# A change to a kernel

A Trainium2 kernel in raw Bass. Each change is traced through the code before it is run; then its result is given, and at the end why.

## The inputs

From the reference program:

~~~python
D_MODEL = 1024
BATCH = 1
SEQ = 256
DEPTH = 1
CHUNK = 64
Q_BLOCK = 2 * CHUNK
HEAD_DIM = 64
CONV_CH = 256
CONV_W = 3
SB_HEADS = 6
FOX_HEADS = 6
SB_DIM = SB_HEADS * HEAD_DIM
FOX_DIM = FOX_HEADS * HEAD_DIM
D_MIX = CONV_CH + SB_DIM + FOX_DIM
D_IN = 3 * CONV_CH + 3 * SB_DIM + 3 * FOX_DIM + FOX_HEADS
N_MOD = 6
N_EXPERTS = 32
TOP_K = 4
D_EXPERT = D_MODEL
SWIGLU_ALPHA = 1.702
SWIGLU_LIMIT = 7.0
EPS = 1e-6
DEPTH_2 = 2
MIX_WIDTH = D_MODEL
A_HEADS = 4
A_HEAD_DIM = MIX_WIDTH // 2 // A_HEADS
A_WIDTH = A_HEADS * A_HEAD_DIM
B_HEADS = 4
B_HEAD_DIM = MIX_WIDTH // 2 // B_HEADS
B_WIDTH = B_HEADS * B_HEAD_DIM
IN_AB = A_WIDTH + 2 * B_WIDTH
CONV_WIDTH = 31
POOL_WINDOWS = (2, 4, 8, 16)
C_GROUPS = len(POOL_WINDOWS)
C_GROUP_DIM = D_MODEL // C_GROUPS
D_FF = int(math.ceil((8 * D_MODEL / 3) / 256) * 256)
N_EVEN = (DEPTH_2 + 1) // 2
N_ODD = DEPTH_2 // 2
RMS_EPS = 1e-6
LN_EPS = 1e-5
_drawn_inputs = setup_inputs
def setup_inputs(seed=0):
    out = dict(first_inputs(seed))
    for name, value in second_inputs(seed + 1).items():
        if name != "x":
            out[name + "_2"] = value
    return out
def setup_inputs(seed=0):
    import zlib
    import numpy as np
    out = dict(_drawn_inputs(seed))
    spreads = {}
    factors = {'sb_q_g': 5.083,
     'sb_k_g': 5.719,
     'fox_q_g': 5.285,
     'fox_k_g': 4.293,
     'router_b': 2.956,
     'b_mlp1': 23.988,
     'b_mlp2': 30.008,
     'conv_b_2': 4.16,
     'conv_ln_b_2': 7.661}
    for name, (base, spread) in spreads.items():
        noise = np.random.default_rng([zlib.crc32(name.encode()), seed]).standard_normal(out[name].shape)
        drawn = base * np.exp(spread * noise) if base else spread * noise
        out[name] = __import__('jax').numpy.asarray(drawn.astype(out[name].dtype))
    for name, factor in factors.items():
        out[name] = (out[name] * factor).astype(out[name].dtype)
    return out
~~~

## The kernel

This version passes the check below. Parts that the changes do not touch are left out, as marked.

~~~python
from contextlib import ExitStack
import numpy as np
import concourse.bass as bass
from concourse import mybir
F32 = mybir.dt.float32
F32R = mybir.dt.float32r
I32 = mybir.dt.int32
ALU = mybir.AluOpType
ACT = mybir.ActivationFunctionType
AX = mybir.AxisListType.X
NRING = 16
SCRATCH = 4096
UNIT = 2048
# ... lines 14 to 17 left out
NFF = 22
BIG = 1.0e30
C_IE, C_T1, C_T2, C_MS, C_CM, C_ONE, C_IOTA, C_END = 0, 384, 512, 640, 768, 1152, 1280, 1408
ROWS = ["norm1_g", "norm2_g", "out_norm_g", "mix0", "mix1", "ffn0", "ffn1"]
RID = {n: i for i, n in enumerate(ROWS)}
GAIN = {"mix0": "mix0", "ffn0": "ffn0", "ffn1": "ffn1"}
CB, CC, CU, SQ, SK, SV, FQ, FK, FV, FL = 0, 256, 512, 768, 1152, 1536, 1920, 2304, 2688, 3072
IN_COLS = [SQ, SK, FV, FQ, FK, SV]
IN_WIDE = [384, 384, 390, 384, 384, 384, 384, 384]
IN_BANKS = [(0, 1), (4, 5), (2, 6), (0, 1), (2, 0), (1, 2), (0, 1), (2, 0)]
PIECES = [(b, kp) for kps in ((0, 1), (2, 3)) for b in range(3) for kp in kps]
PIECES += [(b, kp) for b in range(3, 8) for kp in range(4)]
AT_PIECE = {bk: n for n, bk in enumerate(PIECES)}
# ... lines 31 to 37 stand in the diff
    t = np.zeros((128, C_END), np.float32)
    t[:, C_IE:C_IE + 384] = (np.arange(384)[None, :] == p + 128)
    t[:, C_T1:C_T1 + 128] = (p <= c)
# ... lines 41 to 48 left out
def dft_tables():
    def cs(n, scale):
        k = (np.arange(n)[:, None] * np.arange(n)[None, :]) % n
        a = 2.0 * np.pi * k / n
        return np.cos(a) * scale, np.sin(a) * scale
# ... lines 54 to 67 left out
        lo = np.clip(pos - w // 2, 0, 256)
        hi = np.clip(pos - w // 2 + w, 0, 256)
# ... lines 70 to 79 left out
    def tick(self, name=None):
        self.n += 1
        if name is not None:
            self.counts[name] = (self.key, self.n)
        return self.sem, 1
# ... lines 85 to 89 left out
LOADS = ["c", "const", "const2", "cumr", "x", "rows", "ab", "fb", "rb", "cw", "cwr", "vr", "gq", "rw", "ab2", "b1", "b2", "ps", "final", "out", "again"]
# ... lines 91 to 94 left out
def front_order():
    order = [("modA", k) for k in range(4)] + [("in", 0, 0), ("in", 1, 0), ("modB", 0), ("modB", 1), ("in", 2, 0)]
    order += [("modB", 2), ("modB", 3), ("in", 0, 1), ("in", 1, 1)]
    units = [(2, 1)] + [(b, hf) for b in range(3, 8) for hf in range(2)]
    for n, mods in enumerate(((0,), (1,), (2, 3), (4, 5), (6, 7))):
        order += [("ada", 1, k) for k in mods] + [("in", *units[n])]
    return order + [("in", *u) for u in units[5:]]
def bank_before(b, t):
    users = [(c, s) for c in range(8) for s in range(2) if IN_BANKS[c][s] == IN_BANKS[b][t] and c < b]
    return users[-1] if users else None
# ... lines 105 to 111 stand in the diff
        order += [("w1", e, k) for k in (2, 4, 6)]
        if e + 1 < NEXP:
            order += [("w1", e + 1, 0)]
        order += [("w2", e, k) for k in w2_order(e)]
    post = len(order)
    order += [("abc", c) for c in AB] + [("abr", kk) for kk in range(2)] + [("dft",), ("fm",)]
    order += [("outab", kk) for kk in range(4)]
    for l in range(2):
        if l:
            order += [("pool",), ("pmap",)]
        order += [(w, l, j) for j in range(NFF // 2) for w in ("gate", "up")]
        order += [("down", l, kk) for kk in range(NFF // 2)]
    units, uses, prior, at = {}, [0] * NRING, [None] * NRING, 0
    slots = list(range(8))
    for n, name in enumerate(order):
# ... lines 127 to 136 left out
        before = [prior[s]]
# ... lines 138 to 146 left out
def build(nc, I, out, counts, counting):
    with ExitStack() as ctx:
# ... lines 149 to 154 left out
        at_arena = at_ring + NRING * UNIT * 4
        def rounded(name, at, n):
            return nc.alloc_sbuf_tensor_at(name, [128, n], F32R, offset=at)[:, :]
        PS = ctx.enter_context(nc.psum_tensor("ps", [128, 8, 512], F32))
        PF = PS[:, :, :].rearrange("p b n -> p (b n)")
        sig = {f"{e}_{s}": Signal(f"{e}_{s}", sem(f"s_{e}_{s}"), counts)
               for e in ("pe", "dve", "act") for s in STAGES}
        sig["pe_w1b"] = Signal("pe_w1b", sem("s_pe_w1b"), counts)
        sig["pe_w2b"] = Signal("pe_w2b", sem("s_pe_w2b"), counts)
        sig["pool_front"] = Signal("pool_front", sem("s_pool_front"), counts)
        s_slot = [sem(f"s_slot{i}") for i in range(NRING)]
        s_load = {n: sem(f"s_load_{n}") for n in LOADS}
        def done(name):
            if counting and name not in counts:
                return sig["pe_ada"].sem, 1
            key, n = counts[name]
            return sig[key].sem, n
# ... lines 172 to 175 left out
        def landed(name):
            s, n, _ = units[held(name)[0]]
# ... lines 178 to 193 left out
        CT = lambda a, n=128, p0=0, p1=128: v1(o_c + a, n, p0, p1)
        ident = CT(C_IE + 128)
# ... lines 196 to 223 left out
        o_P = al(6144)
        o_rows = o_P
        PJ = v1(o_P, 6144).rearrange("p (t n) -> p t n", t=2)
# ... lines 227 to 239 left out
        Y = v1(o_ws, 2048).rearrange("p (t n) -> p t n", t=2)
# ... lines 241 to 266 left out
        MODS = [(0, PS[:, 0, 16:24].rearrange("p (c q) -> p q c", q=2)), (2, PS[:, 3, 0:8].rearrange("p (c q) -> p q c", q=2))]
        at_tail = at_ring + 8 * UNIT * 4
        hTH, hTL = (rounded(f"ht{n}", at_tail + 8192 * n, 2048).rearrange("p (k t) -> p k t", k=8) for n in range(2))
        in_bufs = [tuple(rounded(f"wp{q}{n}", at_tail + 16384 + 6272 * q + 3136 * n, 784) for n in range(2))
                   for q in range(5)]
        assert 16384 + 5 * 6272 <= 6 * UNIT * 4
        def in_view(b, t):
            if b < 6:
                return PJ[:, t, IN_COLS[b]:IN_COLS[b] + 384]
            return PJ[:, t, 0:768].rearrange("p (s c) -> p s c", s=3)[:, :, 128 * (b - 6):128 * (b - 6) + 128]
# ... lines 277 to 279 left out
        vw = [[PJ[:, :, c:c + 128] for c in (CU + 128 * g, o, o + 128)] for g, o in enumerate((FK, SK))]
        hr = [v1(o_s1 + 16 + kind * 24, 24) for kind in range(2)]
        mxs, sms = ([v1(o_s1 + o, 8), v1(o_s1 + o + 8, 4)] for o in (216, 228))
        gr = v1(o_s1 + 80, 32).rearrange("p (t g) -> p t g", t=2)
        segs = [(CB, 4, 0), (SQ, 6, 4), (FQ, 6, 10)]
# ... lines 285 to 291 stand in the diff
        o_rw = o_qk + 2048
        rw = v1(o_rw, 256).rearrange("p (k n) -> p k n", k=8)
# ... lines 294 to 318 left out
        HH, HL = (rounded_at(n, o, 2048).rearrange("p (t n) -> p t n", t=2)
# ... lines 320 to 331 left out
        LIN, GLU, SIG = [v1(o_mr, 512), v1(o_mr + 512, 512)], v1(o_mr + 1024, 512), v1(o_qk + 2048, 512)
# ... lines 333 to 397 left out
        rb = [rq[:, 4 + i:5 + i] for i in range(2)]
# ... lines 399 to 406 left out
        def gk(name):
            return lambda k: gcol[:, k, RID[name]:RID[name] + 1]
        def piece(st, n):
# ... lines 410 to 416 stand in the diff
                l = int(st[-1])
# ... lines 418 to 424 stand in the diff
                hi, lo = (w[:, 0:c].rearrange("p (k n) -> p k n", k=2) for w in (hi, lo))
            elif name[0] in ("abc", "gate", "up"):
                src = rows_of(name, 8)[:, :, m * 128:(m + 1) * 128]
                hi, lo = (w.rearrange("p (k n) -> p k n", k=8) for w in (hi, lo))
            elif name[0] == "abr":
                src = rows_of(name, 4)[:, 2 * m:2 * m + 2, :]
                hi, lo = (w.rearrange("p (k n) -> p k n", k=2) for w in (hi, lo))
            else:
                src = rows_of(name, 2)[:, m, :]
            return src, hi, lo, name, len(bufs)
        def emptied(name):
            kind = name[0]
# ... lines 437 to 443 stand in the diff
                    "up": lambda: (f"ffn{name[1]}", 4 * name[2] + 3),
                    "down": lambda: (f"ffn{name[1]}", 2 * NFF + 2 * name[2] + 1),
# ... lines 446 to 456 left out
        def mm3(pe, o, lh, ll, rh, rl, first, last):
            pe.matmul(o, lh, rh, start=first, stop=False)
            pe.matmul(o, lh, rl, start=False, stop=False)
            return pe.matmul(o, ll, rh, start=False, stop=last)
# ... lines 461 to 466 left out
        def _(pe):
# ... lines 468 to 475 left out
            def turn(src, m, bank, name):
                for k in (2 * m, 2 * m + 1):
                    for i in range(2):
                        o = (k % 2) * 256 + i * 128
                        t = pe.transpose(PS[:, bank, o:o + 128], src(i, k), ident)
                t.then_inc(*P.tick((name, m)))
# ... lines 482 to 494 left out
            def mod_turned(h):
                b, v = MODS[h]
                o = 3 * h, 16 - 16 * h
                pe.wait_ge(*done(f"mod {'AB'[h]}"))
# ... lines 499 to 501 left out
                t.then_inc(*P.tick(f"mod {'AB'[h]} turned"))
# ... lines 503 to 529 left out
            def project(*pieces):
                for n in pieces:
                    b, kp = PIECES[n]
                    w = IN_WIDE[b]
                    _, hi, lo, _, _ = piece("in", n)
# ... lines 535 to 638 left out
            def fx_w(g):
# ... lines 640 to 642 left out
                for t in range(2):
                    pe.wait_ge(*done(("land", 2, t)))
                weigh(g, 3 + 3 * g, FV, blocks, "fo")
            def conv(g):
                pe.wait_ge(*done(("vw", g)))
                pe.wait_ge(*done(("conv out", 0) if g else ("land", 6, 1)))
# ... lines 649 to 655 left out
                t.then_inc(*P.tick(("conv", g)))
# ... lines 657 to 699 left out
            conv(0)
# ... lines 701 to 703 left out
            conv(1)
# ... lines 705 to 707 left out
            def ada_half(name, k, bank):
                u = rows_of((name, k), 2)
                pe.wait_ge(*landed((name, k)))
                for q in range(2):
                    for c in range(2):
                        p = 64 * q + 32 * c
# ... lines 714 to 755 stand in the diff
            for i in range(2):
                out_tile(7, i, 0).then_inc(*P.tick(("attended", i, 0)))
            out_tile(6, 0, 1)
            out_tile(7, 0, 1).then_inc(*P.tick(("attended", 0, 1)))
            both = S_[:, :, 0].bitcast(F32)
            pe.wait_ge(*done("mod 2"))
# ... lines 762 to 765 left out
            t.then_inc(*P.tick("scale2 turned"))
            out_tile(6, 1, 1)
            out_tile(7, 1, 1).then_inc(*P.tick(("attended", 1, 1)))
            P = sig["pe_route"]
# ... lines 770 to 785 left out
            pe.wait_ge(s_load["rb"], 16)
# ... lines 787 to 799 left out
            pe.wait_ge(*done("parts kept"))
            pe.wait_ge(*done("cB"))
# ... lines 802 to 809 stand in the diff
            pe.matmul(PS[:, 2, 32:64], CT(C_T1), gt[:, 1, :], start=False, stop=True).then_inc(*P.tick("places"))
            pe.wait_ge(*done(("lgt", 1)))
# ... lines 812 to 814 left out
            for i in range(2):
                t = pe.transpose(PS[0:32, 2, i * 128:(i + 1) * 128], posm[:, i, :], ident)
            t.then_inc(*P.tick("pos turned"))
            P, P2 = sig["pe_moe"], sig["pe_moe2"]
            W1B, W2B = sig["pe_w1b"], sig["pe_w2b"]
            def gather(b, kk, bank):
                for k in (2 * kk, 2 * kk + 1):
# ... lines 822 to 825 left out
                t.then_inc(*P.tick(("gathered", b, kk)))
# ... lines 827 to 1204 left out
            for n in range(8):
                c = 2 * AB[n // 2] + n % 2
                _, hi, lo, _, _ = piece("ab", n)
# ... lines 1208 to 1216 left out
            for u in range(4):
                _, hi, lo, _, _ = piece("ab", 8 + u)
# ... lines 1219 to 1329 left out
            def ffn(l, then):
                st, gu = f"ffn{l}", 4 - 4 * l
                turned(st, 1)
                for j in range(NFF // 2):
                    bg, bu = [(gu, gu + 1), (gu + 2, gu + 3)][j % 2]
                    for bank in (bg, bu):
                        for m in range(2):
                            n = 4 * j + 2 * (bank == bu) + m
                            _, hi, lo, _, _ = piece(st, n)
# ... lines 1339 to 1347 left out
                def down(k, i, ns):
                    _, hi, lo, _, _ = piece(st, 2 * NFF + k)
# ... lines 1350 to 1402 left out
        def _(dve):
            V = sig["dve_ada"]
            def lo(st, n):
                src, h, l, _, _ = piece(st, n)
                dve.wait_ge(*done((st, "hi", n)))
                dve.tensor_tensor(l, src, h.bitcast(F32), ALU.subtract).then_inc(*V.tick((st, "lo", n)))
            def mod_done(b, bank):
                last = {"A": ("modA", 3), "B": ("modB", 3), 1: ("ada", 1, 7), 2: ("scale2", 3), 3: ("gate2", 3)}
                at = {"A": 0, "B": 2, 1: 1, 2: 2, 3: 0}[b]
                dve.wait_ge(*done(last[b]))
                dve.tensor_tensor(modr[:, at, :], PS[:, bank, :], modr[:, at, :], ALU.add).then_inc(*V.tick(f"mod {b}"))
            def a1s1(h):
                v, ks = MODS[h][1], slice(4 * h, 4 * h + 4)
# ... lines 1416 to 1445 left out
            dve.tensor_tensor(S_, halves[:, :, 0, :], halves[:, :, 1, :], ALU.add).then_inc(*V.tick("S"))
# ... lines 1447 to 1471 left out
            def land(b):
# ... lines 1473 to 1476 left out
                dve.tensor_copy(in_view(b, 1), in_psum(b, 1)).then_inc(*V.tick(("land", b, 1)))
# ... lines 1478 to 1486 left out
            def head_norm(kind, c0):
                seg, r = PJ[:, :, c0:c0 + 768], hr[kind]
# ... lines 1489 to 1571 left out
            def fo_kept(g):
# ... lines 1573 to 1575 left out
                for i in range(2):
                    rb = sms[g][:, (1 - i) * n:(2 - i) * n].rearrange("p (h o) -> p h o", o=1).to_broadcast([128, n, 64])
# ... lines 1578 to 1590 left out
            def y_sum(name, src, g0, n):
                dve.wait_ge(*done(("y squares", name)))
                dve.tensor_reduce(gr[:, :, g0:g0 + n], src.rearrange("p t (h d) -> p t h d", d=64), AX, ALU.add).then_inc(
                    *V.tick(("y sums", name)))
            def y_rec(part, g0, n):
                g = gr[:, :, g0:g0 + n]
                dve.wait_ge(*done(("y roots", part)))
                dve.reciprocal(g, g).then_inc(*V.tick(("y rec", part)))
            def y_norm(part, c0, n, g0):
                dve.wait_ge(*done(("y rec", part)))
                for g in range(2):
                    dve.wait_ge(*done(("fo", g)))
                for i in range(2):
                    rb = gr[:, i, g0:g0 + n].rearrange("p (g o) -> p g o", o=1).to_broadcast([128, n, 64])
                    dve.tensor_tensor(Y[:, i, g0 * 64:(g0 + n) * 64].rearrange("p (g d) -> p g d", d=64),
                                      PJ[:, i, c0:c0 + n * 64].rearrange("p (g d) -> p g d", d=64), rb,
                                      ALU.mult).then_inc(*V.tick("Y"))
# ... lines 1608 to 1645 left out
            dve.tensor_tensor(parts[:, 0:128], ident, CT(C_IOTA), ALU.mult).then_inc(*V.tick())
# ... lines 1647 to 1669 left out
            land(5)
# ... lines 1671 to 1678 left out
            land(6)
            los(30)
            conv_in(0)
            los(31)
            so_kept(0)
# ... lines 1684 to 1719 stand in the diff
                xs = X[:, i, ns * 512:(ns + 1) * 512]
                if n == 3:
                    for h in range(2):
                        dve.wait_ge(*done(("sq", "n2", h)))
                        dve.tensor_scalar(rb[h], sqs[h][0], 1.0 / 1024, 1e-6, ALU.mult, ALU.add).then_inc(
                            *V.tick(("rb", "n2", h)))
                    dve.wait_ge(*done("scale2 turned"))
# ... lines 1727 to 1740 left out
            dve.reciprocal(rr[0], rr[0]).then_inc(*V.tick(("rec", "n2", 0)))
# ... lines 1742 to 1746 left out
            dve.tensor_tensor(Jc, ident[0:32, 0:32], PS[0:32, 1, 100:101].to_broadcast([32, 32]), ALU.mult).then_inc(
                *V.tick("Jc"))
            dve.wait_ge(*done(("sd", "n2", 1)))
            dve.reciprocal(rr[1], rr[1]).then_inc(*V.tick(("rec", "n2", 1)))
            dve.wait_ge(*done("slot1"))
            dve.wait_ge(*done("parts"))
            dve.tensor_copy(parts, PS[:, 0, 0:256]).then_inc(*V.tick("parts kept"))
            dve.wait_ge(*done("shifts"))
            dve.tensor_copy(cB, PS[:, 1, 64:96]).then_inc(*V.tick("cB"))
            def h_rest(i, c0, c1):
                dve.wait_ge(*done(("HH", i)))
                for c in range(2):
                    dve.scalar_tensor_tensor(out=apart(HL[:, i, :], c0, c1)[:, :, c, :], in0=pairs(X[:, i, :], c0, c1)[:, :, c, :],
                                             scalar=rr[i], in1=apart(HH[:, i, :].bitcast(F32), c0, c1)[:, :, c, :],
                                             op0=ALU.mult, op1=ALU.subtract).then_inc(*V.tick(("HL", i)))
# ... lines 1762 to 1764 left out
            for i in range(2):
                dve.wait_ge(*done(("rec", "n2", i)))
# ... lines 1767 to 1783 left out
            dve.tensor_tensor(ce, ce, ngt.rearrange("p (t o) -> p t o", o=1).to_broadcast([128, 2, 32]), ALU.add).then_inc(
# ... lines 1785 to 1812 left out
            dve.tensor_tensor(ex, ex, gt, ALU.mult).then_inc(*V.tick("kept"))
            dve.wait_ge(*done("kept"))
            dve.tensor_reduce(nmx[:, 2:4], ex, AX, ALU.add).then_inc(*V.tick("ex sum"))
            dve.wait_ge(*done("ex sum"))
            dve.reciprocal(nmx[:, 2:4], nmx[:, 2:4]).then_inc(*V.tick("ex rec"))
# ... lines 1818 to 1823 stand in the diff
                    dve.tensor_scalar(XGT[0][:, k, :], PS[:, 4 + kk, (k % 2) * 256:(k % 2) * 256 + 256], a2[:, k:k + 1],
                                      sh2[:, k:k + 1], ALU.mult, ALU.add).then_inc(
                        *V.tick(("xgt", 0, kk) if k % 2 else None))
            V, V2 = sig["dve_moe"], sig["dve_moe2"]
            def sgt(Q, k, o, after, name):
                dve.wait_ge(*done(after))
# ... lines 1830 to 1832 left out
            def gates_kept(b):
                dve.wait_ge(*done(("slot gates", b)))
                dve.tensor_copy(gsl[:, 4 * b:4 * b + 4], PS[:, 3, 256:260]).then_inc(*V.tick(("gates kept", b)))
            def acc(tick, b, i, after, name):
                dve.wait_ge(*done(after))
                x = X[:, i, :].rearrange("p (g n) -> p g n", g=2)
                dve.tensor_tensor(x, PS[:, b:b + 2, :], x, ALU.add).then_inc(*tick(name))
            def glu(Q, s, b, nb, gs, after, n_in, n_hid, n_sig, n_out, o=0, turn=0):
                c = slice(o, o + 256 * nb)
                L, G = LIN[s][:, c], GLU[:, c]
# ... lines 1843 to 1848 left out
                dve.wait_ge(*done(after))
# ... lines 1850 to 1852 left out
                dve.scalar_tensor_tensor(out=L, in0=L, scalar=1.0, in1=G, op0=ALU.add, op1=ALU.mult).then_inc(
# ... lines 1854 to 1858 left out
            def ob(tick, s, bank, after, n_f, n_h, n_l):
                dve.wait_ge(*done(after))
                dve.tensor_tensor(OBF, PS[:, bank, :], G2R, ALU.mult).then_inc(*tick(n_f))
                dve.wait_ge(*done(n_h))
                dve.tensor_tensor(OBL[s], OBF, OBH[s].bitcast(F32), ALU.subtract).then_inc(*tick(n_l))
# ... lines 1864 to 1874 left out
            def xgt2(Q, x, nz, after, name):
                dve.wait_ge(*done(after))
# ... lines 1877 to 1882 left out
            def second(e):
                picks2(V2, e, CAP, MORE, ("picks2", e))
                dve.wait_ge(*done(("gathered2", e)))
                dve.tensor_copy(GLU, PS[:, 5, :]).then_inc(*V2.tick(("gathered2 kept", e)))
                sgt(V2, 3 + e % 2, CAP, ("slot gate2", e), ("sgt2", e))
                dve.tensor_copy(gsl2[:, e % 2:e % 2 + 1], PS[:, 3, 260:261]).then_inc(*V2.tick(("gate2 kept", e)))
# ... lines 1889 to 1899 left out
            for e in range(NEXP):
# ... lines 1901 to 1939 left out
                if more:
                    glu(V, 0, b0, 2, gsl[:, e:e + 1], ("w1", e, 7), ("glu in", e), ("hid", e), ("sigmoid", e), ("glu", e),
                        turn=4)
# ... lines 1943 to 2004 left out
            def scale(l, i):
# ... lines 2006 to 2010 left out
                dve.tensor_scalar(rb[i], sqs[i][0], 1.0 / 1024, 1e-6, ALU.mult, ALU.add).then_inc(*V.tick(("rb", l, i)))
# ... lines 2012 to 2205 left out
        def _(act):
            S = sig["act_ada"]
            def hi(st, n):
                src, h, _, name, nb = piece(st, n)
                act.wait_ge(*landed(name))
                if n >= nb:
                    act.wait_ge(*done((st, "used", n - nb)))
                act.activation(h, src, ACT.Copy).then_inc(*S.tick((st, "hi", n)))
# ... lines 2214 to 2238 left out
            def land(b):
# ... lines 2240 to 2256 left out
            def head_turn(kind):
                act.wait_ge(*done("g8"))
                act.wait_ge(*done("KZ zeroed" if kind else "QZ zeroed"))
                for c in range(2 + 2 * kind):
                    act.wait_ge(*done(("heads turned", kind, c // 2)))
                    for j in range(2):
                        p, o = 64 * j, c % 2 * 256
                        act.activation((KZ if c >= 3 else QZ)[p:p + 64, 2 * (c % 3) + j, :],
                                       PS[p:p + 64, 3 + c // 2, o:o + 256], ACT.Copy,
                                       scale=gq[2 * kind + (c >= 3)][p:p + 64, :]).then_inc(*S.tick(("qk act", kind)))
# ... lines 2267 to 2301 left out
            def fx_kept(g):
                act.wait_ge(*done(("ft", g)))
                act.wait_ge(*done(("so", g)))
                act.activation(FET[g], Z[g], ACT.Copy).then_inc(*S.tick(("fb", g)))
# ... lines 2306 to 2311 left out
            def y_root(part, g0, n):
                act.wait_ge(*done(("y sums", part)))
                act.activation(gr[:, :, g0:g0 + n], gr[:, :, g0:g0 + n], ACT.Sqrt, scale=1.0 / 64, bias=eps).then_inc(
                    *S.tick(("y roots", part)))
# ... lines 2316 to 2354 left out
            land(5)
# ... lines 2356 to 2361 left out
            land(6)
            fx_exp(0)
            y_square("sb", part(SV), part(SQ), ("so kept", 0), ("so kept", 1))
# ... lines 2365 to 2388 stand in the diff
                act.activation(G1B[:, hf * 512:(hf + 1) * 512], PS[:, 6 + hf, :], ACT.Copy).then_inc(*S.tick(("G1B", hf)))
            for n in range(6, 8):
                hi("out", n)
            act.wait_ge(s_load["b1"], 64)
            act.wait_ge(*done(("out", "used", 5)))
            act.activation(B1S, B1raw, ACT.Copy).then_inc(*S.tick("B1H"))
            S = sig["act_route"]
            def square2(i, ns):
# ... lines 2397 to 2400 left out
                if ns:
                    act.wait_ge(*S.now())
                    act.wait_ge(*done(("rb", "n2", i)))
                    act.activation(rr[i], sqs[i][1], ACT.Sqrt, scale=1.0 / 1024, bias=rb[i]).then_inc(
# ... lines 2405 to 2410 left out
            for k in range(4):
                act.wait_ge(*done(("x turned", k // 2)))
                act.activation(H2T[:, k, :], PS[:, 4 + k // 2, (k % 2) * 256:(k % 2) * 256 + 256], ACT.Copy,
                               scale=a2[:, k:k + 1]).then_inc(*S.tick(("h2T", k)))
            square2(1, 1)
            for i in range(2):
                act.wait_ge(*done(("rec", "n2", i)))
                for c in range(2):
                    act.activation(apart(HH[:, i, :], 0, 1024)[:, :, c, :], pairs(X[:, i, :], 0, 1024)[:, :, c, :], ACT.Copy,
                                   scale=rr[i]).then_inc(*S.tick(("HH", i)))
# ... lines 2421 to 2423 left out
            def xgt(b, kk, bank):
                act.wait_ge(*done(("gathered", b, kk)))
                for k in (2 * kk, 2 * kk + 1):
                    act.activation(XGT[b % 2][:, k, :], PS[:, bank, (k % 2) * 256:(k % 2) * 256 + 256], ACT.Identity,
                                   scale=a2[:, k:k + 1], bias=sh2[:, k:k + 1]).then_inc(
                        *S.tick(("xgt", b, kk) if k % 2 else None))
            def bias_rows(Q, e, name):
                act.activation(SB1[e % 2], S_[:, :, e:e + 1].to_broadcast([128, 2, 64]), ACT.Copy).then_inc(*Q.tick(name))
# ... lines 2432 to 2435 left out
            act.wait_ge(*done("gate2"))
            act.activation(G2R, PS[:, 6, :], ACT.Copy).then_inc(*S.tick("G2R"))
            S, S2 = sig["act_moe"], sig["act_moe2"]
            SM = S
            def sigmoid(Q, after, name, n=512):
                act.wait_ge(*done(after))
                act.activation(SIG[:, 0:n], GLU[:, 0:n], ACT.Sigmoid, scale=1.702).then_inc(*Q.tick(name))
            def at_(Q, s, after, name):
                act.wait_ge(*done(after))
                act.activation(AT[s], PS[:, 2, :], ACT.Copy).then_inc(*Q.tick(name))
            def obh(tick, s, after, name):
                act.wait_ge(*done(after))
                act.activation(OBH[s], OBF, ACT.Copy).then_inc(*tick(name))
            def rest(e, tick, tick2):
                n0 = S2.n if e < NEXP - 1 else n2
                with act.If(here > CAP):
                    act.wait_ge(*done(("a turned2", e)))
                    act.activation(AT[1][:, 0:256], PS[:, 2, 0:256], ACT.Copy).then_inc(*tick2(("at2", e)))
# ... lines 2454 to 2534 left out
            def high(l, i, qs):
                for q, b, ks in turns(l, i):
                    if q in qs:
                        act.wait_ge(*done(("n turned", l, i, q)))
                        for k in ks:
                            t = act.activation(HTH[:, k, 128 * i:128 * i + 128], turn_at(b, k, l, i), ACT.Copy,
                                               scale=gk(GAIN[l])(k))
# ... lines 2542 to 2704 left out
            act.activation(OUT[:, 1, 512:1024], OUT[:, 1, 512:1024], ACT.Copy, scale=rr[1]).then_inc(*S.tick(("out", 1, 1)))
        @block.gpsimd
        def _(pool):
            G = sig["pool_front"]
# ... lines 2709 to 2714 left out
            pool.wait_ge(*done("mod zeroed"))
# ... lines 2716 to 2730 left out
            pool.memset(v1(o_hT, 1536), 0.0).then_inc(*G.tick("KZ blank"))
            pool.wait_ge(*done("mod A turned"))
            pool.memset(modr[:, 0, :], 0.0).then_inc(*G.tick("mod 0 zeroed"))
            pool.wait_ge(*done("mod B turned"))
            pool.memset(modr[:, 2, :], 0.0).then_inc(*G.tick("mod 2 zeroed"))
            pool.wait_ge(*done("mod 0 zeroed"))
            pool.wait_ge(*done("mod 2 zeroed"))
# ... lines 2738 to 2740 left out
            pool.wait_ge(*G.now())
            pool.memset(KZ[64:66, 0:6:2, :], 1.0).then_inc(*G.tick())
            pool.memset(KZ[0:2, 1:6:2, :], 1.0).then_inc(*G.tick("KZ zeroed"))
# ... lines 2744 to 2749 left out
            pool.memset(QZ[64:66, 0:6:2, :], 1.0).then_inc(*G.tick())
            pool.memset(QZ[0:2, 1:6:2, :], 1.0).then_inc(*G.tick("QZ ones"))
# ... lines 2752 to 2754 left out
            def strict(g, after, name):
                n = 128 * len(HEADS[g])
                d = SL[g][:, n:3 * n].rearrange("p (b n) -> p b n", n=128)
                pool.wait_ge(*done(after))
                pool.tensor_tensor(d, d, CT(C_MS).rearrange("p (b n) -> p b n", b=1).to_broadcast(
                    [128, 2 * len(HEADS[g]), 128]), ALU.mult).then_inc(*G.tick(name))
            def tapped(g):
                pool.wait_ge(*done(("conv in", g)))
                pool.wait_ge(*done("cwb"))
                pool.wait_ge(*done(("heads turned", 1, 2)))
                for w in range(3):
                    pool.tensor_tensor(vw[g][w], PJ[:, :, CC + 128 * g:CC + 128 * g + 128],
                                       cwb[:, w:w + 1, 128 * g:128 * g + 128].to_broadcast([128, 2, 128]),
                                       ALU.mult).then_inc(*G.tick(("vw", g)))
# ... lines 2769 to 2771 left out
            pool.dma_start(rw.rearrange("p (m c) n -> p m (c n)", c=2),
                           I["router_w"][0].rearrange("(m p c) n -> p m (c n)", p=128, c=2)).then_inc(s_load["rw"], 16)
            for g in range(2):
# ... lines 2775 to 2791 stand in the diff
            for g in range(2):
                small("b2", B2[64 * g:64 * g + 32, :], I["b_mlp2"][0][:, 512 * g:512 * g + 512])
            pool.wait_ge(*done("B1H"))
            for g in range(2):
                p0 = 32 + 64 * g
                pool.tensor_tensor(B1S[p0:p0 + 32, :], B1raw[p0:p0 + 32, :], B1S[p0:p0 + 32, :].bitcast(F32),
                                   ALU.subtract).then_inc(*G.tick("B1S"))
            pool.wait_ge(*done(("HH", 1)))
            upper = v1(o_P + 2048, 512)
            pool.wait_ge(*done(("x1", 1, 1)))
            pool.wait_ge(*done(("rec", "n2", 1)))
            pool.wait_ge(*done("B1S"))
            pool.tensor_tensor(upper, X[:, 1, 512:1024], rr[1].to_broadcast([128, 512]), ALU.mult).then_inc(
                *G.tick("upper scaled"))
            pool.wait_ge(*done("upper scaled"))
            pool.wait_ge(*done(("HH", 1)))
            for c in range(2):
                pool.tensor_tensor(apart(HL[:, 1, :], 512, 1024)[:, :, c, :], pairs(upper, 0, 512)[:, :, c, :],
                                   apart(HH[:, 1, :].bitcast(F32), 512, 1024)[:, :, c, :], ALU.subtract).then_inc(
                    *G.tick("HL upper"))
            pool.wait_ge(*done(("HTL", "mix0", 1, 1)))
            pool.memset(v1(o_f + 1024, 4 * UP), 0.0).then_inc(*G.tick("u zeroed"))
            for h in range(2):
                for w in range(1, NPT):
# ... lines 2816 to 2820 left out
                    pool.tensor_tensor(pair(PC, h), pair(PC, h), tap_buf(h, w), ALU.add).then_inc(*G.tick(("tapped", h, w)))
# ... lines 2822 to 2826 left out
            for g in range(4):
                for c in range(2):
                    pool.tensor_scalar(pm[:, g, c, :], pm[:, g, c, :], gk("mix1")(2 * g + c), None, ALU.mult).then_inc(
                        *G.tick())
            pool.wait_ge(*G.now())
# ... lines 2832 to 2838 left out
        def _(sp):
            def fill(name, view, src):
                s, _, before = units[name]
# ... lines 2842 to 2862 left out
            def mod_half(part, k):
                for c in range(2):
                    rows = I["w_ada"][0][256 * k + 128 * c:256 * k + 128 * c + 128, 0:2048]
                    fill((part, k), lambda u: u[:, 1024 * c:1024 * c + 1024].rearrange("p (q n) -> p q n", q=2),
                         rows.rearrange("p (q h n) -> p h q n", q=2, h=2)[:, "AB".index(part[-1]), :, :])
# ... lines 2868 to 2870 left out
            for name in front_order():
                if name[0] in ("modA", "modB"):
                    mod_half(*name)
                else:
                    (w_in if name[0] == "in" else ada)(*name[1:])
                if name == ("in", 0, 1):
# ... lines 2877 to 2883 stand in the diff
                fill_rows(("gate2", k), I["w_ada"][0], k * 256, 2, 5120, 1024)
            def w1_rows(e, k):
                return I["w_mlp1"][0, e][k * 128:k * 128 + 256, :].rearrange("(p c) n -> p (c n)", c=2)
            def w1(e, ks):
                for k in ks:
# ... lines 2889 to 2936 left out
            for hf in range(2):
                c = slice(512 * hf, 512 * hf + 512)
                sp.wait_ge(*done(("out", 1, hf)))
# ... lines 2940 to 2955 left out
    arrays.update(const=constants(), dft=dft_tables(), pool=pool_tables())
# ... lines 2957 to 2962 left out
~~~

## The check

Each version is built for the chip and then run in the instruction-level simulator with its race detector on. The run must end, and the outputs must be finite and agree with the reference within bounds. A version can fail by a data race, a semaphore race, a deadlock, NaN or inf, wrong values, a read of memory that it has not written, or a refusal by the build. The simulator fills memory that was never written with NaN and refuses most reads of bytes that still belong to an earlier tile.

## Change 1, to the kernel above

~~~diff
--- before.py
+++ after.py
@@ -31,7 +31,11 @@
 HEADS = [range(4), range(4, 6)]
 AB = (0, 2, 1, 3)
 NPT = 13
-YB = (3, 6, 7, 5)
+YB = (5, 6, 7, 4)
+OUT_K = (2, 3, 4, 5, 0, 1, 6, 7)
+OUT_KK = (1, 2, 0, 3)
+YL_AT = (0, 6, 2, 5, 1, 3, 4, 7)
+Y_PARTS = {"sb": (2, 3), "fox": (4, 5, 6, 7), "conv": (0, 1)}
 def constants():
     p = np.arange(128)[:, None]
     c = np.arange(128)[None, :]
@@ -105,7 +109,7 @@
 def ring_order():
     order = front_order()
     first = len(order)
-    order += [("scale2", k) for k in range(4)] + [("out", kk) for kk in range(4)] + [("gate2", k) for k in range(4)]
+    order += [("scale2", k) for k in range(4)] + [("out", kk) for kk in OUT_KK] + [("gate2", k) for k in range(4)]
     experts = len(order)
     order += [("w1", 0, 0)]
     for e in range(NEXP):
@@ -285,7 +289,9 @@
         G1B = v1(o_P, 1024)
         XT = v1(o_P + 1024, 2048).rearrange("p (b n) -> p b n", b=4)
         yH = rounded("yh", at_arena + 4 * o_hT, 2048).rearrange("p (k t) -> p k t", k=8)
-        yL = rounded("yl", at_arena + 4 * (o_P + 4096), 2048).rearrange("p (k t) -> p k t", k=8)
+        yL_all = rounded("yl", at_arena + 4 * (o_P + 4096), 2048).rearrange("p (k t) -> p k t", k=8)
+        def yL(k):
+            return yL_all[:, YL_AT[k], :]
         out_bufs = [tuple(rounded(f"wo{q}{n}", at_arena + 4 * (at + 1024 * n), 1024) for n in range(2))
                     for q, at in enumerate((o_qk, o_ws + 2048, o_ws))]
         H2T = T2k.rearrange("p t n -> p (t n)").rearrange("p (k t) -> p k t", k=8)
@@ -410,7 +416,7 @@
             if st == "in":
                 name, bufs = ("in", PIECES[n][0], PIECES[n][1] // 2), in_bufs
             elif st == "out":
-                name, bufs = ("out", n // 2), out_bufs
+                name, bufs = ("out", OUT_K[n] // 2), out_bufs
             elif st == "ab":
                 name, bufs = ("abc", AB[n // 2]) if n < 8 else ("abr", n // 2 - 4), ab_bufs
             else:
@@ -418,7 +424,7 @@
                 name = (("gate", "up")[n % 4 // 2], l, n // 4) if n < 2 * NFF else ("down", l, (n - 2 * NFF) // 2)
                 bufs = ffn_bufs
             hi, lo = bufs[n % len(bufs)]
-            m = n % 2
+            m = OUT_K[n] % 2 if st == "out" else n % 2
             if name[0] == "in":
                 c = 2 * IN_WIDE[name[1]]
                 src = unit(name)[:, c * m:c * m + c].rearrange("p (k n) -> p k n", k=2)
@@ -437,7 +443,7 @@
             if kind in ("in", "out", "abc", "abr", "gate", "up", "down"):
                 st, n = {
                     "in": lambda: ("in", AT_PIECE[name[1], 2 * name[2] + 1]),
-                    "out": lambda: ("out", 2 * name[1] + 1),
+                    "out": lambda: ("out", 2 * OUT_KK.index(name[1]) + 1),
                     "abc": lambda: ("ab", 2 * AB.index(name[1]) + 1),
                     "abr": lambda: ("ab", 9 + 2 * name[1]),
                     "gate": lambda: (f"ffn{name[1]}", 4 * name[2] + 1),
@@ -714,42 +720,54 @@
                         t = pe.matmul(PS[p:p + 32, bank, :], cTp[:, 2 * k + c, :], u[:, c, q * 512:(q + 1) * 512],
                                       start=k == 0, stop=k == 3)
                 t.then_inc(*P.tick((name, k)))
-            pe.wait_ge(*done(("fb", 0)))
+            def y_turn(part):
+                for k in Y_PARTS[part]:
+                    for i in range(2):
+                        o = (k % 2) * 256 + i * 128
+                        t = pe.transpose(PS[:, YB[k // 2], o:o + 128], Y[:, i, k * 128:(k + 1) * 128], ident)
+                t.then_inc(*P.tick(("y turned", part)))
+            P = sig["pe_oproj"]
+            pe.wait_ge(*done("Y sb"))
+            pe.wait_ge(*done(("fo kept", 1)))
+            y_turn("sb")
+            P = sig["pe_front"]
+            for t in range(2):
+                pe.wait_ge(*done(("land", 7, t)))
             for k in range(4):
-                ada_half("scale2", k, 4)
-            pe.wait_ge(*done(("land", 7, 0)))
-            for k in range(4):
-                ada_half("gate2", k, 2)
+                ada_half("scale2", k, 2)
             P = sig["pe_oproj"]
             pe.wait_ge(*done("Y"))
-            pe.wait_ge(*done("Y sb"))
-            for m in range(4):
-                turn(lambda i, k: Y[:, i, k * 128:(k + 1) * 128], m, YB[m], "y turned")
-            def out_tile(k, i, ns):
-                _, hi, lo, _, _ = piece("out", k)
+            y_turn("fox")
+            pe.wait_ge(*done("Y conv"))
+            y_turn("conv")
+            def out_tile(n, i, ns):
+                _, hi, lo, _, _ = piece("out", n)
+                k = OUT_K[n]
                 c = slice(512 * ns, 512 * ns + 512)
-                return mm3(pe, PS[:, 2 * i + ns, :], yH[:, k, i * 128:(i + 1) * 128], yL[:, k, i * 128:(i + 1) * 128],
-                           hi[:, c], lo[:, c], k == 0, k == 7)
-            def out_piece(k):
-                pe.wait_ge(*done(("out", "lo", k)))
-                if k % 2 == 0:
-                    pe.wait_ge(*done(("yL", k // 2)))
+                return mm3(pe, PS[:, 2 * i + ns, :], yH[:, k, i * 128:(i + 1) * 128], yL(k)[:, i * 128:(i + 1) * 128],
+                           hi[:, c], lo[:, c], n == 0, n == 7)
+            def out_piece(n):
+                pe.wait_ge(*done(("out", "lo", n)))
+                pe.wait_ge(*done(("yL", OUT_K[n])))
                 for ns in range(2):
                     for i in range(2):
-                        t = out_tile(k, i, ns)
-                t.then_inc(*P.tick(("out", "used", k)))
-            pe.wait_ge(*done("mod 3"))
+                        t = out_tile(n, i, ns)
+                t.then_inc(*P.tick(("out", "used", n)))
+            pe.wait_ge(*done(("conv out", 1)))
+            pe.wait_ge(*done("mod 2"))
             out_piece(0)
             out_piece(1)
             out_piece(2)
             for hf in range(2):
-                pe.wait_ge(*done(("yL", 1 + hf)))
+                for k in (2 + 2 * hf, 3 + 2 * hf):
+                    pe.wait_ge(*done(("yL", k)))
                 mod_row(6 + hf, 2, hf).then_inc(*P.tick(("gate1", hf)))
             out_piece(3)
             out_piece(4)
             out_piece(5)
             pe.wait_ge(*done(("out", "lo", 6)))
-            pe.wait_ge(*done(("yL", 3)))
+            for k in OUT_K[6:]:
+                pe.wait_ge(*done(("yL", k)))
             for i in range(2):
                 out_tile(6, i, 0)
             pe.wait_ge(*done(("out", "lo", 7)))
@@ -802,8 +820,8 @@
             for i in range(2):
                 t = pe.matmul(PS[:, 1, i * 32:(i + 1) * 32], parts[:, i * 128:(i + 1) * 128], J, start=True, stop=True)
             t.then_inc(*P.tick("logits"))
-            for n in range(9):
-                pe.matmul(PS[:, 3, 128 * (n % 4):128 * (n % 4) + 128], ident, ident, start=True, stop=True)
+            for k in range(4):
+                ada_half("gate2", k, 3)
             pe.wait_ge(*done("chosen"))
             pe.matmul(PS[:, 2, 0:32], CT(C_T1), gt[:, 0, :], start=True, stop=True)
             pe.matmul(PS[:, 2, 32:64], ones, gt[:, 0, :], start=True, stop=False)
@@ -1684,36 +1702,39 @@
             so_kept(1)
             fx_mask(1)
             fx_max(1)
+            y_sum("sb", PJ[:, :, SV:SV + 384], 4, 6)
             land(7)
             conv_in(1)
             conv_out(0)
-            y_sum("sb", PJ[:, :, SV:SV + 384], 4, 6)
+            y_rec("sb", 4, 6)
             fx_rec(0)
             y_sum("conv 0", vw[0][0], 0, 2)
             fx_rec(1)
             fo_kept(0)
             lo("out", 0)
             fo_kept(1)
+            lo("out", 1)
             conv_out(1)
             y_sum("fox", PJ[:, :, FV:FV + 384], 10, 6)
             y_sum("conv 1", vw[1][0], 2, 2)
             V = sig["dve_oproj"]
-            y_rec("fox", 4, 12)
+            def y_low(*ks):
+                for k in ks:
+                    o, g = (k % 2) * 256, gk("out_norm_g")(k)
+                    dve.wait_ge(*done(("yH", k)))
+                    dve.scalar_tensor_tensor(out=yL(k)[:, :], in0=PS[:, YB[k // 2], o:o + 256], scalar=g,
+                                             in1=yH[:, k, :].bitcast(F32), op0=ALU.mult, op1=ALU.subtract).then_inc(
+                        *V.tick(("yL", k)))
+            y_rec("fox", 10, 6)
+            y_rec("conv 1", 0, 4)
             y_norm("fox", FQ, 6, 10)
-            y_rec("conv 1", 0, 4)
-            y_norm("conv 1", CB, 4, 0)
-            lo("out", 1)
+            y_low(2)
             dve.wait_ge(s_load["ab2"], 64)
-            mod_done(2, 4)
-            mod_done(3, 2)
-            for m in range(4):
-                dve.wait_ge(*done(("yH", m)))
-                for k in (2 * m, 2 * m + 1):
-                    o, g = (k % 2) * 256, gk("out_norm_g")(k)
-                    dve.scalar_tensor_tensor(out=yL[:, k, :], in0=PS[:, YB[m], o:o + 256], scalar=g,
-                                             in1=yH[:, k, :].bitcast(F32), op0=ALU.mult, op1=ALU.subtract).then_inc(
-                        *V.tick(("yL", m) if k % 2 else None))
-            for n in range(2, 8):
+            mod_done(2, 2)
+            y_low(3, 4, 5)
+            lo("out", 2)
+            y_low(0, 1, 6, 7)
+            for n in range(3, 8):
                 lo("out", n)
             dve.wait_ge(*done(("G1B", 1)))
             for n, (i, ns) in enumerate(((0, 0), (1, 0), (0, 1), (1, 1))):
@@ -1818,6 +1839,7 @@
             dve.wait_ge(*done("ex rec"))
             dve.tensor_tensor(gate, ex, nmx[:, 2:4].rearrange("p (t o) -> p t o", o=1).to_broadcast([128, 2, 32]),
                               ALU.mult).then_inc(*V.tick("gate"))
+            mod_done(3, 3)
             for kk in (1, 3):
                 dve.wait_ge(*done(("gathered", 0, kk)))
                 for k in (2 * kk, 2 * kk + 1):
@@ -2365,24 +2387,31 @@
             fx_exp(1)
             land(7)
             fx_kept(0)
+            y_root("sb", 4, 6)
             y_square("conv 0", vw[0][0], part(CB, 128), ("conv out", 0))
             fx_kept(1)
             act.wait_ge(*done(("fz", 1)))
             hi("out", 0)
+            act.wait_ge(*done(("fo", 1)))
+            hi("out", 1)
             y_square("fox", part(FV), part(FQ), ("fo kept", 0), ("fo kept", 1))
             y_square("conv 1", vw[1][0], part(CB + 128, 128), ("conv out", 1))
             S = sig["act_oproj"]
-            y_root("fox", 4, 12)
+            def y_high(part, *ks):
+                act.wait_ge(*done(("y turned", part)))
+                for k in ks:
+                    o = (k % 2) * 256
+                    act.activation(yH[:, k, :], PS[:, YB[k // 2], o:o + 256], ACT.Copy, scale=gk("out_norm_g")(k)).then_inc(
+                        *S.tick(("yH", k)))
+            y_high("sb", 2, 3)
+            y_root("fox", 10, 6)
             y_root("conv 1", 0, 4)
-            act.wait_ge(*done(("fo", 1)))
-            hi("out", 1)
-            for m in range(4):
-                act.wait_ge(*done(("y turned", m)))
-                for k in (2 * m, 2 * m + 1):
-                    o = (k % 2) * 256
-                    act.activation(yH[:, k, :], PS[:, YB[m], o:o + 256], ACT.Copy, scale=gk("out_norm_g")(k)).then_inc(
-                        *S.tick(("yH", m)))
-            for n in range(2, 6):
+            y_high("fox", 4, 5)
+            act.wait_ge(*done(("y turned", "conv")))
+            hi("out", 2)
+            y_high("conv", 0, 1)
+            y_high("fox", 6, 7)
+            for n in range(3, 6):
                 hi("out", n)
             for hf in range(2):
                 act.wait_ge(*done(("gate1", hf)))
@@ -2775,17 +2804,18 @@
                 strict(g, ("se", g), ("sb", g))
             for g in range(2):
                 tapped(g)
-            pool.wait_ge(*done(("y rec", "fox")))
-            for g in range(2):
-                pool.wait_ge(*done(("fo", g)))
-            c0, n, g0 = segs[1]
-            for i in range(2):
-                rb = gr[:, i, g0:g0 + n].rearrange("p (g o) -> p g o", o=1).to_broadcast([128, n, 64])
-                pool.tensor_tensor(Y[:, i, g0 * 64:(g0 + n) * 64].rearrange("p (g d) -> p g d", d=64),
-                                   PJ[:, i, c0:c0 + n * 64].rearrange("p (g d) -> p g d", d=64), rb,
-                                   ALU.mult).then_inc(*G.tick("Y sb"))
-            pool.wait_ge(*done("Y"))
-            pool.wait_ge(*done("Y sb"))
+            def y_norm(seg, after, name):
+                c0, n, g0 = seg
+                pool.wait_ge(*done(("y rec", after)))
+                for i in range(2):
+                    rb = gr[:, i, g0:g0 + n].rearrange("p (g o) -> p g o", o=1).to_broadcast([128, n, 64])
+                    pool.wait_ge(*done(("fo", i)))
+                    pool.tensor_tensor(Y[:, i, g0 * 64:(g0 + n) * 64].rearrange("p (g d) -> p g d", d=64),
+                                       PJ[:, i, c0:c0 + n * 64].rearrange("p (g d) -> p g d", d=64), rb,
+                                       ALU.mult).then_inc(*G.tick(name))
+            y_norm(segs[1], "sb", "Y sb")
+            y_norm(segs[0], "conv 1", "Y conv")
+            pool.wait_ge(*done("Y conv"))
             for j in range(4):
                 small("b1", B1raw[32 * j:32 * j + 32, :], I["b_mlp1"][0][:, j // 2 * 1024:j // 2 * 1024 + 1024])
             pool.wait_ge(*done(("out", "used", 5)))
@@ -2877,7 +2907,7 @@
                     small("const2", v1(o_c + 384, C_END - 384), I["const"][:, 384:C_END])
             for k in range(4):
                 fill_rows(("scale2", k), I["w_ada"][0], k * 256, 2, 4096, 1024)
-            for kk in range(4):
+            for kk in OUT_KK:
                 fill_rows(("out", kk), I["w_out"][0], kk * 256, 2, 0, 1024)
             sp.wait_ge(*done(("in", "used", 31)))
             for k in range(4):
~~~

### Trace

1. The hunks in order.
- `YB` becomes (5, 6, 7, 4); `OUT_K`, `OUT_KK`, `YL_AT`, `Y_PARTS` are new.
- `ring_order`, `piece`, `emptied` and the SP fills follow `OUT_KK`/`OUT_K`.
- `yL(k)` is slice `YL_AT[k]` of the region at `o_P + 4096`.
- PE: `y_turn` in three parts; scale2 moves to bank 2; the waits on `("fb", 0)` and `"mod 3"` go; gate2 moves to the route stage, bank 3, replacing nine filler matmuls.
- DVE: the sb sum and reciprocal move up; `y_low` per k; the conv norm leaves; `mod_done(3, 3)` follows "gate".
- ACT: `y_root("sb")`, `y_high` per part, `hi("out", 1)` earlier, new wait before `hi("out", 2)`.
- Pool: `y_norm` for sb and conv; the b1 loads wait on "Y conv" only.

2. Weight indices. n=0: `OUT_K[0]=2`, unit ("out",1), m=0. n=4: k=0, unit 0, m=0. n=7: k=7, unit 3, m=1. `emptied`: kk=1→1, kk=2→3, kk=0→5, kk=3→7, each the last piece of its unit. `start` is `n == 0` and `stop` is `n == 7`, in issue order. The indices agree.

3. Does `yL(k)` overwrite live `PJ` data? Offset 4096 of `PJ` is t=1, column 1024. Slot s covers columns 1024+256s onward.
- k=2: slot 2, columns 1536–1791, SV. `y_low(2)` follows `y_sum("sb")`, and `yH 2` descends from "Y sb", which follows that sum's completion.
- k=3: slot 5, columns 2304–2559, FK, holding `vw[0][1..2]`, read by `conv(0)`, earlier on PE than `y_turn("sb")`.
- k=4: slot 1, columns 1280–1535, the end of `vw[1][2]` (1280–1407), read by `conv(1)`, which precedes `y_turn("fox")`.
- k=5: slot 3, columns 1792–2047, reaching into FQ. `yH 5` needs `("y turned","fox")`, which needs "Y", so the DVE read of FQ is complete.
- k=0, 1, 6, 7: slots 0, 6, 4, 7 (SQ/SK, FK/FV, FQ, FV), all behind "y turned conv" on ACT. Their readers are done.

4. Banks for the transposes. sb k=2,3 uses `YB[1]`=6. Fox uses 7 (k=4,5) and 4 (k=6,7). Conv uses 5. `fx_w` writes bank 3+3g, so 3 and 6. `("fo kept", 1)` guards bank 6, and in DVE order covers `fo_kept(0)` as well. Which of banks 4, 5 and 7 `Z` and `ft` use sits in lines left out. "Y" follows `y roots fox`, which comes after `fx_kept(0)` and `fx_kept(1)` on ACT, so the removed `("fb", 0)` wait is implied for the fox and conv turns.

5. Bank 2 for scale2. `IN_BANKS[7] = (2, 0)`; PE waits `("land", 7, t)` for both t. DVE `mod_done(2, 2)` waits `("scale2", 3)`. PE waits "mod 2" before `out_piece(0)` writes banks 0–3, and also waits `("conv out", 1)`. Bank 2 is ordered on both sides.

6. Two engines on one bank. The Trainium skill, "PSUM — Partial Sum Buffer", states that ScalarE and VectorE on the same bank and quadrant at once collide, reads against reads and disjoint columns included. Before the change the tick `("yH", m)` was recorded twice per m, and the name kept the second count, so `dve.wait_ge(*done(("yH", m)))` waited for both ACT reads of bank `YB[m]`. Now the tick is `("yH", k)`, one per half, and `y_low` waits `("yH", k)` alone.
- Bank 7: `y_high("fox", 4, 5)` reads columns 0:256, ticks `yH 4`, then reads 256:512. DVE `y_low(3, 4, 5)` at k=4 waits `yH 4` and reads `PS[:, 7, 0:256]` on all 128 partitions. Is ACT's k=5 read ordered against it? The DVE's other waits since `y_low(2)` are `yH 3`, `ab2` and `("scale2", 3)`; none covers `yH 5`. ACT waits on nothing from the DVE between k=4 and k=5. The two reads are unordered, and if the DVE is idle at that wait they start together.
- Bank 5: `y_low(0, ...)` after `yH 0`, against ACT's k=1 read. The preceding `lo("out", 2)` waits `("out","hi",2)`, which ACT ticks just before `y_high("conv", 0, 1)`. It covers neither read. Unordered again.
- Bank 4: k=6 on DVE against k=7 on ACT, same pattern.
- Bank 6: `y_low(2)` follows `y_rec("fox")`, which waits `y roots fox`, ticked on `act_oproj` after `yH 3`. This pair is closed.
Three bank pairs therefore have a cross-engine PSUM access with no order. Whether the simulator's detector reports a read against a read in disjoint columns, the Trainium skill does not say; the hardware rule is broken either way.

7. `Y` writers and `out_bufs`. `Y` sits at `o_ws`. `Y` columns 0–255 come from "Y conv", 256–639 from "Y sb", 640–1023 from "Y". `y_turn("sb")` reads k=2,3 (256–511); `y_turn("fox")` reads k=4 (512–639, "Y sb", waited earlier) and k=5–7. `out_bufs[2]` is at `o_ws`, over `Y`; `hi("out", 2)` waits `("y turned","conv")`, the last transpose, and `lo("out", 2)` waits that hi. Pool trip i=0 waits only `("fo", 0)`, but "y rec sb" on the DVE precedes `fx_rec`, so `("fo", 1)` is not implied there; whether `fo` 1 reads bytes of `Y[:, 0]` is decided in lines left out.

8. `gr` slices. sb 4:10, fox 10:16, conv 0:4; each is summed, rooted and inverted once. `y_root("conv 1", 0, 4)` waits the conv 1 sum, later on the DVE than the conv 0 sum. Pool reads 4:10 while the DVE writes other columns, which do not overlap.

9. The b1 loads lose `done("Y")`. "Y conv" needs `y rec conv 1`, which now precedes `y_norm("fox")` on the DVE, so the loads may overlap the fox norm. That norm reads FQ, `gr` and writes `Y`. The place of `B1raw` is left out.

10. `yH` is written early, at `o_hT`, where `KZ blank` points. `y_high("sb")` waits a PE tick that follows all earlier score matmuls in PE order. `mod_row(6 + hf)` waits `yL` 2,3 and 4,5, the last readers of banks 6 and 7.

11. Cycles. ACT `y_root("sb")` needs the DVE sb sum, placed before `land(7)`; `y_rec("sb")` then precedes `fx_rec(0)`. ACT's `land(7)` and `fx_kept(0)` depend on PE work that could need DVE steps after `y_rec("sb")`; `("ft", 0)` is ticked in lines left out. `lo("out", 1)` waits `hi 1`, which waits `("fo", 1)` from PE, ahead of `y_turn`. `out_piece(0)` needs `yL 2`, `lo 0` and "mod 2", all early on the DVE. `hi 3` needs `used 0`. No printed cycle.

12. gate2 in bank 3. It follows "logits", where the fillers also wrote. `mod_done(3, 3)` adds into `modr[:, 0]`. The PE row matmul that ticks "gate2", and the later bank-3 writes of "slot gates", are left out, and no wait on "mod 3" for them appears in the diff, which removed the only printed PE wait on it. This is a second possible race, met later.

13. Weighing. The first printed fault is step 6: DVE `y_low` k=4 reads bank 7 while ACT's k=5 read of the same bank has no order against it, repeated on banks 5 and 4. The missing order holds on every schedule. Steps 9 and 12 are possible races resting on unseen lines. A pass requires that the detector ignore read-read bank sharing and that the unseen lines close the rest. The forecast is a data race.

Verdict before the run: it fails with a data race (chance of passing: 35 in 100).

### Result

The version failed with a data race.

~~~text
PsumBankConflict: PSUM bank conflict (core 0): DVE READ(ps) and the earlier Activation READ(ps) both use PSUM bank 7, partitions 0-31, and nothing orders them: the earlier instruction is Activation instruction #115 and engine DVE is only synchronized with Activation instructions through #114.
Prior Instruction I-33244 : ACT Activation out=[dt.float32r@yh_61_set+1280:[[2048, 128], [1, 256]]] in=[dt.float32@ps_set+3840:[[4096, 128], [1, 256]], 0, dt.float32@arena_set+3493:[[23512, 128], [1, 1]], 0] func=ActivationFunctionType.Copy  update:S[s_act_oproj]++1
Current Instruction I-26016 : DVE TensorScalarPtr wait:S[s_act_oproj]>=5 out=[dt.float32r@yl_62_set+256:[[2048, 128], [1, 256]]] in=[dt.float32@ps_set+3584:[[4096, 128], [1, 256]], dt.float32@arena_set+3486:[[23512, 128], [1, 1]], dt.float32@yh_61_set+1024:[[2048, 128], [1, 256]]] op0=AluOpType.mult reverse0=False op1=AluOpType.subtract reverse1=False apply_transpose=False is_tensor_scalar_addr=False is_scalar_tensor_tensor=True is_tensor_tensor_scan=False negate_second_output=False  update:S[s_dve_oproj]++1
~~~

## Trying a fix

Step 6 found it: `y_low(4)` waits `s_act_oproj` >= 5, tick `("yH", 4)`, while Activation's k=5 read of bank 7, instruction #115, lacks order against it. Waiting for the odd half's tick, `k | 1`, also cures banks 5 and 4.

~~~diff
--- before.py
+++ after.py
@@ -1722,5 +1722,5 @@
                 for k in ks:
                     o, g = (k % 2) * 256, gk("out_norm_g")(k)
-                    dve.wait_ge(*done(("yH", k)))
+                    dve.wait_ge(*done(("yH", k | 1)))
                     dve.scalar_tensor_tensor(out=yL(k)[:, :], in0=PS[:, YB[k // 2], o:o + 256], scalar=g,
                                              in1=yH[:, k, :].bitcast(F32), op0=ALU.mult, op1=ALU.subtract).then_inc(
~~~

Each pair 2/3, 4/5, 0/1 and 6/7 shares one bank, and ACT ticks the odd half last, so the new wait covers both reads and the needed `yH` slice. Both halves on ACT run without a DVE step between them, so no cycle arises. Left-out lines may still hide a second race: the bank 3 reuse and missing "mod 3" wait of step 12, or `B1raw` of step 9. A pass is more likely than not. Chance of passing: 77 in 100.

The patched version passed the check.

The patched version passed, which confirms step 6's cause for bank 7 (it was not run on a chip). The patch cures the fault and keeps the rest of the change; it gives up the overlap of DVE's even-half read with ACT's odd-half read of one bank. Banks 5 and 4 had no failing message of their own. The forecast's risks in steps 9 and 12 were guesses at left-out lines.

## Why change 1 failed

The deciding rule is in the Trainium skill, "PSUM — Partial Sum Buffer": two engines that access one bank and 32-partition quadrant at the same time collide, read against read and in disjoint columns too. Before the change both copies of a bank ticked `("yH", m)`, `tick` kept the later count, and the DVE waited for both.

A chip would be harmed whenever the reads overlap: the page reports `PSUM_COLLISION`, status 1004 and mostly wrong read data.

The trace in hindsight. The forecast of the first run was right, by the real cause, which step 6 named. The result settles its doubt: the detector reports read against read in disjoint columns.

Step 7's doubt about `("fo", 1)` and `Y[:, 0]` rested on left-out lines, as did those of steps 4, 9, 11 and 12. Step 3 calls columns 1280–1407 the end of `vw[1][2]`; they are all of it, and its argument is unchanged. The patched version keeps the lines that those steps question, and the check raised nothing there. The bank 5 and 4 pairs were not reported, since the first run stopped before them; the same repair line orders them.

To carry over. When a tick that covered a whole PSUM bank is split into one tick per half, check that each access of the first engine to that bank and quadrant is ordered against the second engine's, reads included, not only the half whose data it needs.
